# A change to a kernel

A Trainium2 kernel in Tile. Each change is traced through the code before it is run; then its result is given, and at the end why.

## The inputs

From the reference program:

~~~python
D_MODEL = 2048
BATCH = 1
SEQ = 256
DEPTH = 1
RET_HEADS = 4
RET_QK_DIM = 64
RET_V_DIM = 128
RET_WIDTH = RET_HEADS * RET_V_DIM
RET_CHUNK = 128
RET_COLS = 2 * RET_HEADS * RET_QK_DIM + 2 * RET_WIDTH
RWKV_HEADS = 8
RWKV_HEAD_DIM = 64
RWKV_WIDTH = RWKV_HEADS * RWKV_HEAD_DIM
RWKV_DECAY_RANK = 96
RWKV_A_RANK = 96
RWKV_GATE_RANK = 256
RWKV_GN_EPS = 64e-5
RWKV_COLS = 3 * RWKV_WIDTH + RWKV_DECAY_RANK + RWKV_A_RANK + RWKV_GATE_RANK
MOBA_HEADS = 8
MOBA_HEAD_DIM = 128
MOBA_WIDTH = MOBA_HEADS * MOBA_HEAD_DIM
MOBA_BLOCK = 256
MOBA_TOPK = 3
MOBA_Q_CHUNK = 32
MOBA_COLS = 3 * MOBA_WIDTH
NEG_INF = -1e30
MIX_WIDTH = RET_WIDTH + RWKV_WIDTH + MOBA_WIDTH
IN_COLS = RET_COLS + RWKV_COLS + MOBA_COLS
D_FF = 5632
CONV_WIDTH = 3
NORM_EPS = 1e-6
kernel_name = "hybrid_retention_rwkv7_moba_convffn_trunk"
_drawn_inputs = setup_inputs
def setup_inputs(seed: int = 0) -> dict:
    key = jax.random.key(seed)
    ks = jax.random.split(key, 24)
    D, L = D_MODEL, DEPTH
    f32 = jnp.float32
    def nrm(k, shape, scale):
        return jax.random.normal(k, shape, f32) * scale
    ratio = (jnp.arange(RWKV_WIDTH, dtype=f32) / (RWKV_WIDTH - 1)) ** 0.85
    return {
        "x": nrm(ks[0], (BATCH, SEQ, D), 1.0),
        "c": nrm(ks[1], (BATCH, D), 1.0),
        "w_in": nrm(ks[2], (L, D, IN_COLS), D ** -0.5),
        "w_out": nrm(ks[3], (L, MIX_WIDTH, D), MIX_WIDTH ** -0.5),
        "rwkv_mu": jax.random.uniform(ks[4], (L, RWKV_COLS), f32),
        "rwkv_w0": (-6.5 + 5.0 * ratio)[None, :] + nrm(ks[5], (L, RWKV_WIDTH), 0.1),
        "rwkv_w_up": nrm(ks[6], (L, RWKV_DECAY_RANK, RWKV_WIDTH), 0.1 * RWKV_DECAY_RANK ** -0.5),
        "rwkv_a0": nrm(ks[7], (L, RWKV_WIDTH), 0.1),
        "rwkv_a_up": nrm(ks[8], (L, RWKV_A_RANK, RWKV_WIDTH), RWKV_A_RANK ** -0.5),
        "rwkv_g_up": nrm(ks[9], (L, RWKV_GATE_RANK, RWKV_WIDTH), RWKV_GATE_RANK ** -0.5),
        "rwkv_k_k": 0.85 + nrm(ks[10], (L, RWKV_WIDTH), 0.05),
        "rwkv_k_a": 1.0 + nrm(ks[11], (L, RWKV_WIDTH), 0.05),
        "rwkv_r_k": -0.04 + nrm(ks[12], (L, RWKV_HEADS, RWKV_HEAD_DIM), 0.1),
        "rwkv_ln_w": 1.0 + nrm(ks[13], (L, RWKV_WIDTH), 0.05),
        "rwkv_ln_b": nrm(ks[14], (L, RWKV_WIDTH), 0.02),
        "w_ffn_up": nrm(ks[15], (L, D, 2 * D_FF), D ** -0.5),
        "ffn_conv_w": nrm(ks[16], (L, CONV_WIDTH, 2 * D_FF), CONV_WIDTH ** -0.5),
        "ffn_conv_b": nrm(ks[17], (L, 2 * D_FF), 0.02),
        "w_ffn_down": nrm(ks[18], (L, D_FF, D), D_FF ** -0.5),
        "w_ada": nrm(ks[19], (L, D, 6 * D), 0.5 * D ** -0.5),
        "b_ada": nrm(ks[20], (L, 6 * D), 0.02),
        "norm_mix": 1.0 + nrm(ks[21], (L, D), 0.05),
        "norm_ffn": 1.0 + nrm(ks[22], (L, D), 0.05),
        "norm_final": 1.0 + nrm(ks[23], (D,), 0.05),
    }
def setup_inputs(seed=0):
    import zlib
    import numpy as np
    out = dict(_drawn_inputs(seed))
    spreads = {}
    factors = {'rwkv_w_up': 64.0,
     'rwkv_a0': 8.0,
     'rwkv_k_k': 200.0,
     'rwkv_k_a': 8.0,
     'rwkv_ln_w': 64.0,
     'rwkv_ln_b': 200.0,
     'ffn_conv_b': 27.508,
     'norm_mix': 3.893,
     'norm_ffn': 10.114}
    for name, (base, spread) in spreads.items():
        noise = np.random.default_rng([zlib.crc32(name.encode()), seed]).standard_normal(out[name].shape)
        drawn = base * np.exp(spread * noise) if base else spread * noise
        out[name] = __import__('jax').numpy.asarray(drawn.astype(out[name].dtype))
    for name, factor in factors.items():
        out[name] = (out[name] * factor).astype(out[name].dtype)
    return out
~~~

## The kernel

This version passes the check below. Parts that the changes do not touch are left out, as marked.

~~~python
import math
import numpy as np
import concourse.bass as bass
import concourse.tile as tile
from concourse import mybir
F32 = mybir.dt.float32
F32R = mybir.dt.float32r
I32 = mybir.dt.int32
AF = mybir.ActivationFunctionType
OP = mybir.AluOpType
AX = mybir.AxisListType
T = 256
D = 2048
NF = 16
DFF = 5632
NP = DFF // 128
EPS = 1e-6
GN_EPS = 64e-5
S_TILES = [12, 13, 14, 15, 4, 5, 6, 7]
W_TILES = [0, 1, 2, 3, 8, 9, 10, 11]
R_TILES = list(range(16, 28))
M_TILES = list(range(28, 52))
VISITS = (28, 12, 14)
UP_BEGUN = (22, 8, 4)
def spread(*lists):
    keyed = [((i + 0.5) / len(a), n, x) for n, a in enumerate(lists) for i, x in enumerate(a)]
    return [x for _, _, x in sorted(keyed, key=lambda v: v[:2])]
def weight_order():
    order = {}
    def build(m, visits, nk):
        left = {}
        out = []
        for t, ks in visits:
            n = left.get(t, nk)
            left[t] = n - len(ks)
            part = (3 if left[t] == 0 else 0) if n == nk else (2 if left[t] == 0 else 1)
            out += [(t, k, k == ks[0], k == ks[-1], part) for k in ks]
        assert not any(left.values())
        order[m] = out
    out, done = [], {}
    def visit(t, upto):
        a = done.get(t, 0)
        done[t] = upto
        if upto > a:
            part = 3 if upto - a == NF else 0 if a == 0 else 2 if upto == NF else 1
            out.extend((t, k, k == a, k == upto - 1, part) for k in range(a, upto))
    for f in range(4):
        out += [(t, f, f == 0, False, 3) for t in S_TILES] + [(t, f, f == 0, f == 3, 0) for t in W_TILES]
    for t in W_TILES:
        done[t] = 4
    others = R_TILES + M_TILES
    n1, m2, m3 = VISITS
    phases = [[(t, 4) for t in spread(others[:12], others[12:n1])],
              spread([(t, 8) for t in others[n1:]], [(t, 8) for t in others[:m2]]),
              [(t, 12) for t in W_TILES + others[:m3]]]
    for g, visits in enumerate(phases):
        for i in range(4):
            f = 4 * g + 4 + i
            n = len(visits)
            for t, k in visits[n * i // 4:n * (i + 1) // 4]:
                visit(t, k)
            out += [(t, f, False, f == NF - 1, 3) for t in S_TILES]
    for t in W_TILES + others:
        visit(t, NF)
    order["in"] = out
    K = lambda a, b: list(range(4 * a, 4 * b))
    early, rest = K(0, 1) + K(2, 3), K(3, 4)
    build("out", [(t, early) for t in range(8)] + [(t, early + rest) for t in range(8, NF)]
          + [(t, rest + K(1, 2)) for t in range(8)] + [(t, K(1, 2)) for t in range(8, NF)], NF)
    pairs = []
    n = 0
    for b in UP_BEGUN:
        pairs.append(list(range(n, n + b)))
        n += b
    v = [(t, K(0, g + 1)) for g in range(3) for i in pairs[g] for t in (i, NP + i)]
    whole = list(range(n, NP))
    last = spread(*pairs) + whole
    for i in last:
        g = next((g for g in range(3) if i in pairs[g]), -1)
        v += [(t, K(g + 1, 4)) for t in (i, NP + i)]
    build("up", v, NF)
    build("down", [(t, last) for t in range(NF)], NP)
    return order, {i: n for n, i in enumerate(last)}
ORDER, RANK = weight_order()
VEC = {}
# ... lines 86 to 91 left out
NVEC = _n
CST = {}
_n = 0
for _name, _w in (("ident", 128), ("mean", 1), ("one", 1), ("sel", 2), ("d16", 2), ("par", 2), ("blk", 128),
                  ("mask", 256), ("ndist", 256)):
    CST[_name] = (_n, _w)
    _n += _w
NCST = _n
def constants():
    c = np.zeros((128, NCST), np.float64)
    p = np.arange(128)[:, None]
    i = np.arange(128)[None, :]
    def put(name, a):
        o, w = CST[name]
        c[:, o:o + w] = a
    put("ident", p == i)
    put("blk", p // 64 == i // 64)
    same = p // 32 == i // 32
    put("mask", np.concatenate([same & (p < i), same & (p <= i)], 1))
    own = np.where(p >= i, -(p - i), -1e30)
    put("ndist", np.concatenate([-(128 + p - i), own], 1))
    put("mean", 1.0 / D)
    put("one", 1.0)
    put("sel", p // 64 == np.arange(2)[None, :])
    put("d16", (p % 32) // 16 == np.arange(2)[None, :])
    put("par", p % 2 == np.arange(2)[None, :])
    dec = np.zeros((128, 4, 256))
    j = np.arange(128)[:, None]
    t = np.arange(256)[None, :]
    for h in range(4):
        lg = math.log1p(-(2.0 ** (-5 - h)))
        dec[:, h] = np.where(t >= j, np.exp(lg * np.maximum(t - j, 0)), 0.0) * 64 ** -0.5
    return c.astype(np.float32), dec.reshape(128, -1).astype(np.float32)
ADA = {"mix_shift": 0, "mix_gain": 16, "g1": 32, "ffn_shift": 48, "ffn_gain": 64, "g2": 80}
RAWB, EXTRA, CONVB, AHEAD = 3, 2, 3, 2
LATE_ADA = (16, 4, 4, 2, 0, 7, 9, 6)
EARLY = 6
WAITS = (8, 20, 24)
TASKS = 5
LEAD = ((112, 0), (145, 8), (152, 6), (164, 4), (172, 3), (186, 1))
def trunk(tc, A):
    nc = tc.nc
    V, S, PE, G = nc.vector, nc.scalar, nc.tensor, nc.gpsimd
    from contextlib import ExitStack
    ctx = ExitStack()
    def pool(name, bufs, **kw):
        return ctx.enter_context(tc.tile_pool(name=name, bufs=bufs, **kw))
    const = pool("const", 1)
    arena = pool("arena", 30)
    stream = pool("stream", 1)
    small = pool("small", 1)
    region = ctx.enter_context(ExitStack())
    extra = region.enter_context(tc.tile_pool(name="extra", bufs=EXTRA))
    mixer, tail = [], []
    def new_stage(pools, name, **kw):
        region.close()
        pools.append(region.enter_context(tc.tile_pool(name=name, reuse_waits="tile", **kw)))
    psum = pool("psum", 1, space=bass.MemoryType.PSUM)
    count = [0]
    def nm(s):
        count[0] += 1
        return f"{s}{count[0]}"
    def s4(name, dt=F32):
        return arena.tile([128, 4, T], dt, tag="s4", name=nm(name))
    def s2(name, dt=F32):
        return mixer[0].tile([128, 512], dt, tag="s2", name=nm(name), bufs=5)
    def s1(name, dt=F32):
        return mixer[0].tile([128, T], dt, tag="s1", name=nm(name), bufs=7)
    def tiny(name, w, dt=F32, bufs=4):
        return small.tile([128, w], dt, tag=f"t{w}", name=nm(name), bufs=bufs)
    alive = [0]
    def done(n=1):
        alive[0] -= n
    def bank(name="bg"):
        alive[0] += 1
        return psum.tile([128, 512], F32, tag="bg", name=nm(name), bufs=4)
    def flat(ap):
        return ap.rearrange("p a b -> p (a b)")
    def rsqrt(x, w):
        y = tiny("rsy", w)
        a = tiny("rsa", w)
        yi = y.bitcast(I32)
        V.tensor_scalar(yi, x.bitcast(I32), 1, None, op0=OP.logical_shift_right)
        V.tensor_scalar(yi, yi, -1.0, float(0x5F3759DF), op0=OP.mult, op1=OP.add)
        for _ in range(3):
            V.scalar_tensor_tensor(a, y, -0.5, y, op0=OP.mult, op1=OP.mult)
            V.tensor_tensor(a, a, x, op=OP.mult)
            V.scalar_tensor_tensor(y, a, 1.5, y, op0=OP.add, op1=OP.mult)
        return y
    cst = const.tile([128, NCST], F32, name="cst")
    vec = const.tile([128, NVEC], F32, name="vec")
    vsplit, csplit = VEC["cw0"][0], CST["blk"][0]
    S.dma_start(vec[:, 0:vsplit], A["vec"][:, 0:vsplit])
    S.dma_start(cst[:, 0:csplit], A["cst"][:, 0:csplit])
    def K(name, a=0, b=None):
        o, w = CST[name]
        return cst[:, o + a:o + (w if b is None else b)]
    def vv(name, i=0, n=1):
        o, _ = VEC[name]
        return vec[:, o + i:o + i + n]
    ident = K("ident")
    XT = [s4("x") for _ in range(4)]
    for g in range(4):
        nc.sync.dma_start(XT[g], A["xT"][:, 4 * g:4 * g + 4, :])
    def mix(a, b):
        out = []
        n = max(len(a), 1)
        j = 0
        for i, x in enumerate(a):
            out.append(x)
            want = (i + 1) * len(b) // n
            out += b[j:want]
            j = want
        return out + b[j:]
    def ada(kind, fs):
        return [("ada", p, f) for f in fs for p in ((kind,) if kind[0] == "g" else (kind + "_shift", kind + "_gain"))]
    blk = {m: [("w", m, b) for b in range(len(ORDER[m]) // 16)] for m in ORDER}
    win, out, up, down = (blk[m] for m in ("in", "out", "up", "down"))
    def begun(m, f):
        return next(n for n, o in enumerate(ORDER[m]) if o[1] >= f) // 16
    stream_items = []
    for f in range(4):
        stream_items += ada("mix", [f]) + win[f:f + 1]
    cut = [begun("in", f) for f in range(4, NF)]
    for f in range(4, NF):
        part = win[4 if f == 4 else cut[f - 5]:cut[f - 4]]
        stream_items += mix(part[:-1], ada("mix", [f])) + part[-1:]
    n_extra = len(stream_items)
    n_lead = len(stream_items) + len(win) - cut[-1] + 16
    late = ada("g1", range(NF)) + ada("ffn", range(NF))
    cut_up = [begun("up", 4 * g) for g in range(4)]
    parts = [(win[cut[-1]:], 0)] + [(out[n:n + 5], 0) for n in range(0, 20, 5)]
    parts += [(up[cut_up[g]:cut_up[g + 1]], 2) for g in range(3)]
    for n, (part, after) in zip(LATE_ADA, parts):
        n_part = len(part) - after
        stream_items += mix(part[:n_part], late[:n]) + part[n_part:]
        late = late[n:]
    cut = cut_up
    stream_items += mix(up[cut[3]:-2], ada("g2", range(4))) + up[-2:]
    stream_items += mix(down[:30], ada("g2", range(4, NF))) + down[30:]
    raws = []
    kinds = []
    chunks = []
    loaded = [0]
    consumed = [0]
    def lead():
        c = len(chunks)
        return next((n for end, n in LEAD if c < end), 0)
    def place(it):
        n = loaded[0]
        held = [kinds[i] for i in range(consumed[0], n)]
        if it[0] == "w" and n >= n_lead and held.count("arena") < lead():
            return "arena", [flat(s4("raw")) for _ in range(2)]
        if held.count("raw") + held.count("extra") < RAWB + EXTRA * (n < n_extra):
            if n < n_extra and n % 5 in (1, 3):
                return "extra", [extra.tile([128, 2048], F32, tag="raw", name=nm("raw"))]
            return "raw", [stream.tile([128, 2048], F32, tag="raw", name=nm("raw"), bufs=RAWB)]
        return None
    def pump():
        while loaded[0] < len(stream_items):
            it = stream_items[loaded[0]]
            got = place(it)
            if got is None:
                return
            kinds.append(got[0])
            raws.append(got[1])
            src = A["w_" + it[1]][it[2]] if it[0] == "w" else A["w_ada"][ADA[it[1]] + it[2]]
            w = 2048 // len(got[1])
            for i, r in enumerate(got[1]):
                nc.sync.dma_start(r, src[:, w * i:w * i + w])
            loaded[0] += 1
            if loaded[0] == 9:
                nc.sync.dma_start(cst[:, csplit:], A["cst"][:, csplit:])
                nc.sync.dma_start(vec[:, vsplit:], A["vec"][:, vsplit:])
    pump()
    silu_c = const.tile([128, 16], F32, name="silu_c")
    S.activation(silu_c, vv("c", 0, 16), AF.Silu)
    cb = const.tile([128, D], F32, name="cb")
    def ybank(name):
        return psum.tile([128, 512], F32, tag="y", name=nm(name), bufs=1)
    def mean_square(x):
        acc = None
        for g in range(4):
            sq = s4("sq")
            S.activation(sq, x[g], AF.Square)
            if acc is None:
                acc = sq
            else:
                V.tensor_tensor(acc, acc, sq, op=OP.add)
        V.tensor_tensor(acc[:, 0:2], acc[:, 0:2], acc[:, 2:4], op=OP.add)
        V.tensor_tensor(acc[:, 0], acc[:, 0], acc[:, 1], op=OP.add)
        ms = ybank("ms")
        for h in range(2):
            PE.matmul(ms[:, h:h + 1], acc[:, 0, 128 * h:128 * h + 128], K("mean"), start=(h == 0), stop=True,
                      skip_group_check=True)
        return ms
    def norm_bcast(ms, name):
        m = tiny("m", 2)
        V.tensor_scalar(m, ms[:, 0:2], EPS, None, op0=OP.add)
        r = rsqrt(m, 2)
        out = ybank(name)
        for h in range(2):
            PE.matmul(out[:, 128 * h:128 * h + 128], r[:, h:h + 1].to_broadcast([128, 128]), ident,
                      start=True, stop=True)
        return out
    XN = {"mix": XT}
    RS = {}
    def norm_scale(ms, kind):
        ps = norm_bcast(ms, "rs")
        RS[kind] = small.tile([128, T], F32, tag="rs", name="rs_" + kind)
        S.copy(RS[kind], ps[:, 0:T])
    ms = mean_square(XT)
    for g in range(4):
        ps = psum.tile([128, 512], F32, tag="bg", name=nm("cb"), bufs=4)
        for j in range(4):
            PE.matmul(ps[:, 128 * j:128 * j + 128], silu_c[:, 4 * g + j:4 * g + j + 1].to_broadcast([128, 128]), ident,
                      start=True, stop=True)
        S.copy(cb[:, 512 * g:512 * g + 512], ps)
    norm_scale(ms, "mix")
    mod = {n: const.tile([128, NF], F32, name=f"mod_{n}") for n in ADA}
    bias1 = const.tile([128, 96], F32, name="bias1")
    V.tensor_scalar(bias1, vv("b_ada", 0, 96), 1.0, None, op0=OP.add)
    H = {}
    known = {}
    def ada_block(p, f, raw):
        m = mod[p][:, f:f + 1]
        V.scalar_tensor_tensor(raw, raw, 1.0, cb, op0=OP.mult, op1=OP.mult, accum_out=m)
        if p[-4:] == "gain":
            V.scalar_tensor_tensor(m, m, bias1[:, ADA[p] + f:ADA[p] + f + 1], vv("norm_" + p[:3], f), op0=OP.add,
                                   op1=OP.mult)
            known[p[:3]] = f + 1
            if p[:3] in XN:
                h_tile(p[:3], f)
        else:
            V.tensor_tensor(m, m, vv("b_ada", ADA[p] + f), op=OP.add)
    def split(g, sl, src):
        if g not in MX:
            MX[g] = s4("mxhi", F32R), s4("mxlo", F32R)
        hi, lo = (flat(x)[:, sl] if isinstance(sl, slice) else x[:, :, sl[0]] for x in MX[g])
        S.copy(hi, src)
        V.tensor_tensor(lo, src, hi.bitcast(F32), op=OP.subtract)
    def h_tile(kind, f):
        g, j = f // 4, f % 4
        if g not in H:
            H[g] = s4("hhi", F32R), s4("hlo", F32R)
        hi, lo = H[g]
        gain, shift = (mod[kind + n][:, f:f + 1] for n in ("_gain", "_shift"))
        xn = small.tile([128, T], F32, tag="xn", name=nm("xn"), bufs=2)
        V.scalar_tensor_tensor(xn, XN[kind][g][:, j], gain, RS[kind], op0=OP.mult, op1=OP.mult)
        S.activation(hi[:, j], xn, AF.Identity, bias=shift)
        V.scalar_tensor_tensor(lo[:, j], xn, shift, hi[:, j].bitcast(F32), op0=OP.add, op1=OP.subtract)
    hooks = {}
    pos = [0]
    half_of = [0]
    def convert_until(c):
        while len(chunks) <= c and pos[0] < len(stream_items):
            it = stream_items[pos[0]]
            raw = raws[pos[0]]
            if it[0] == "ada":
                ada_block(it[1], it[2], raw[0])
            else:
                half = half_of[0]
                hi = stream.tile([128, 8, 128], F32R, tag="hi", name=nm("hi"), bufs=CONVB)
                lo = stream.tile([128, 8, 128], F32R, tag="lo", name=nm("lo"), bufs=CONVB)
                src = raw[half] if len(raw) == 2 else raw[0][:, 1024 * half:1024 * half + 1024]
                S.copy(flat(hi), src)
                V.tensor_tensor(flat(lo), src, flat(hi).bitcast(F32), op=OP.subtract)
                chunks.append((it[1], 16 * it[2] + 8 * half, hi, lo))
                half_of[0] = 1 - half
                if half_of[0]:
# ... lines 362 to 369 left out
    def group_tile(t):
        g = t // 4
        if g not in proj:
            proj[g] = s4(f"proj{g}_")
        return proj[g][:, t % 4]
    moba_tiles = {}
    def evac_in(t, part, ps):
        if t < 28:
            dst = group_tile(t)
            if ps.shape[-1] == 512:
                dst = proj[t // 4][:, t % 4:t % 4 + 2].rearrange("p a b -> p (a b)")
        else:
            if t // 4 not in moba_tiles:
                moba_tiles[t // 4] = s4("mb")
            dst = moba_tiles[t // 4][:, t % 4]
        if part in (0, 3):
            S.copy(dst, ps)
        else:
            V.tensor_tensor(dst, ps, dst, op=OP.add)
        if part == 2:
            if t == W_TILES[-1]:
                first_task[0] = (rwkv(), 0)
            if t == R_TILES[-1]:
                tasks.append((retention(), 0))
                hold.add(0)
            if t >= 28 and t % 3 == 0:
                tasks.append((moba((t - 28) // 3), 2))
    MX = {}
    finished = set()
    def retention():
# ... lines 400 to 405 left out
        ss = const.tile([128, 8], F32, name="ret_ss")
        O = s4("ret_o")
        Ov = O.rearrange("p a b -> p (a b)").rearrange("p (a b) -> p a b", a=8)
        yield 2
        for h in range(4):
            pb = slice(64 * (h % 2), 64 * (h % 2) + 64)
            q, k = q2k2[pb, h // 2], q2k2[pb, 2 + h // 2]
            sc = bank("ret_s")
            PE.matmul(sc[:, 0:256], k[:, 0:128], q, start=True, stop=True)
            PE.matmul(sc[:, 256:384], k[:, 128:256], q[:, 128:256], start=True, stop=True)
            vt = bank("ret_v")
            for j in range(2):
                PE.transpose(vt[:, 128 * j:128 * j + 128], vg[:, h, 128 * j:128 * j + 128], ident)
# ... lines 419 to 439 left out
        V.tensor_scalar(m, ss, EPS, None, op0=OP.add)
# ... lines 441 to 475 left out
        rs = tiny("rs", 2)
# ... lines 477 to 502 left out
    def rwkv():
        omu = const.tile([128, 16], F32, name="omu")
        V.tensor_scalar(omu, vv("mu", 0, 16), -1.0, 1.0, op0=OP.mult, op1=OP.add)
        oka = const.tile([128, 4], F32, name="oka")
        V.tensor_scalar(oka, vv("k_a", 0, 4), -1.0, 1.0, op0=OP.mult, op1=OP.add)
        wua = arena.tile([128, 2, 512], F32, tag="s4", name="wua")
        S.copy(wua[:, 0, 0:1], proj[3][:, 3, 0:1])
        G.dma_start(wua, A["wua"])
        gup = arena.tile([128, 2, 512], F32, tag="s4", name="gup")
        S.copy(gup[:, 0, 0:1], proj[3][:, 3, 0:1])
        G.dma_start(gup, A["g_up"])
        def shift(grp):
            x = proj[grp]
            m = s4("rwm")
            for j in range(4):
                t = 4 * grp + j
                S.activation(m[:, j], x[:, j], AF.Copy, scale=omu[:, t:t + 1])
                V.scalar_tensor_tensor(m[:, j, 1:], x[:, j, 0:T - 1], vv("mu", t), m[:, j, 1:],
                                       op0=OP.mult, op1=OP.add)
            return m
# ... lines 523 to 580 left out
        while 0 not in finished:
# ... lines 582 to 584 left out
        PC = const.tile([128, 4, 8], F32, name="pc")
        R = [arena.tile([128, 8, 128], F32, tag="s4", name=f"R{h}") for h in range(2)]
        vT, bT, kT = (arena.tile([128, 2, 512], F32, tag="s4", name=n) for n in ("vT", "bT", "kT"))
# ... lines 588 to 645 left out
        X = {}
        YV = arena.tile([128, 2, 512], F32, tag="s4", name="yv")
# ... lines 648 to 699 left out
        for n in (2, 4, 8):
            for m, b in enumerate(range(0, 16, 2 * n)):
                lo, up = slice(b, b + n), slice(b + n, b + 2 * n)
                tv = tmp[:, n ** 3 * m:n ** 3 * (m + 1)].rearrange("p (c j k) -> p c j k", c=n, j=n)
                pv = pr[:, n * n * m:n * n * (m + 1)].rearrange("p (c j) -> p c j", c=n)
                V.tensor_tensor(tv, adv[:, None, up, lo].to_broadcast([128, n, n, n]),
                                xv[:, lo, None, lo].to_broadcast([128, n, n, n]), op=OP.mult)
                V.tensor_reduce(pv, tv, axis=AX.X, op=OP.add)
            for m, b in enumerate(range(0, 16, 2 * n)):
                lo, up = slice(b, b + n), slice(b + n, b + 2 * n)
                tv = tmp[:, n ** 3 * m:n ** 3 * (m + 1)].rearrange("p (c i j) -> p c i j", c=n, i=n)
                pv = pr[:, n * n * m:n * n * (m + 1)].rearrange("p (c j) -> p c j", c=n)
                V.tensor_tensor(tv, xv[:, up, up].rearrange("p j i -> p i j")[:, None].to_broadcast([128, n, n, n]),
                                pv[:, :, None, :].to_broadcast([128, n, n, n]), op=OP.mult)
                V.tensor_reduce(xv[:, lo, up], tv, axis=AX.X, op=OP.add)
            yield
# ... lines 716 to 722 left out
        bd = [arena.tile([128, 8, 128], F32, tag="s4", name=f"bd{h}") for h in range(2)]
# ... lines 724 to 733 left out
        for h in range(2):
            for g in range(2):
                y = bank("y")
                for e in range(4):
                    hd = 4 * g + e
                    PE.matmul(y[:, 128 * e:128 * e + 128], bd[h][:, hd], R[h][:, hd], start=(e == 0), stop=True,
                              skip_group_check=True)
                yield
                y1 = s2("y1")
                S.activation(y1, y, AF.Copy, scale=K("d16", 0, 1))
                yield 1
                zp = bank("zp")
                for e in range(4):
                    PE.matmul(zp[:, 128 * e:128 * e + 128], X[h, g][:, e, 0:128], y1[:, 128 * e:128 * e + 128],
# ... lines 748 to 753 left out
                for e in range(4):
                    hd = 4 * g + e
                    PE.matmul(y[:, 128 * e:128 * e + 128], bd[h][:, hd], z1[:, 128 * e:128 * e + 128], start=False,
                              stop=True, skip_group_check=True)
                yield
                S.copy(R[h][:, 4 * g:4 * g + 4], y.rearrange("p (a b) -> p a b", a=4))
                done()
                yield 1
            mt = bank("mt")
            for f in range(4):
                m = s1("m1c")[:, 0:128]
# ... lines 765 to 770 left out
        U = arena.tile([128, 2, 512], F32, tag="s4", name="U")
        sb = mixer[0].tile([128, 4, 128], F32, name="sb")
        pcs = mixer[0].tile([128, 4, 128], F32, name="pcs")
        V.memset(sb, 0.0)
        mixed = s4("mix_rwkv")
        for h in range(2):
            y = psum.tile([128, 512], F32, tag="y", name=f"yps{h}", bufs=1)
            for hd in range(8):
                cs = slice(64 * hd, 64 * hd + 64)
                PE.matmul(y[:, cs], ident, YV[:, h, cs], start=(hd == 0), stop=False, skip_group_check=True)
            yield 2
            for q in range(4):
# ... lines 783 to 787 left out
                if c > 0:
                    ups = bank("u")
                    for f in range(4):
                        PE.matmul(ups[pb, 128 * f:128 * f + 128], M1[:, f, ts], sb[:, f], start=True, stop=True)
                    for f in range(4):
                        PE.matmul(y[pb, 128 * f:128 * f + 128], Rt[:, f, ts], sb[:, f], start=False, stop=False,
                                  skip_group_check=True)
                if c < 7:
                    sp = bank("sp")
                    for f in range(4):
                        fs = slice(128 * f, 128 * f + 128)
                        PE.matmul(sp[:, fs], kT[pb, h, fs], vT[pb, h, fs], start=(f == 0), stop=False,
                                  skip_group_check=True)
                if c > 0:
                    V.tensor_tensor(uu, ups[pb].rearrange("p (a b) -> p a b", a=8), u0, op=OP.add)
                    done()
                    if c < 7:
                        for f in range(4):
                            S.activation(pcs[:, f], sb[:, f], AF.Copy, scale=PC[:, f, c:c + 1])
                else:
                    V.tensor_copy(uu, u0)
                yield
                if c < 7:
                    for f in range(4):
                        fs = slice(128 * f, 128 * f + 128)
                        PE.matmul(sp[:, fs], bT[pb, h, fs], U[pb, h, fs], start=False, stop=True,
                                  skip_group_check=True)
                    spv = sp.rearrange("p (a b) -> p a b", a=4)
                    for e in range(2):
                        eb = slice(64 * e, 64 * e + 64)
                        es = slice(64 * e, 64 * e + 64)
                        if c > 0:
                            V.tensor_tensor(sb[eb, :, es], spv[eb, :, es], pcs[eb, :, es], op=OP.add)
                        else:
                            V.tensor_copy(sb[eb, :, es], spv[eb, :, es])
                    done()
                yield 2 * (q < 3)
            for hd in range(8):
                PE.matmul(y[:, 64 * hd:64 * hd + 64], X[h, hd // 4][:, hd % 4, 128:256],
                          U[:, h, 64 * hd:64 * hd + 64], start=False, stop=True, skip_group_check=True)
            yield
            y8 = y.rearrange("p (a b) -> p a b", a=8)
            mean = tiny("mean", 8)
            V.tensor_reduce(mean, y8, axis=AX.X, op=OP.add)
            V.tensor_scalar(mean, mean, -1.0 / 64, None, op0=OP.mult)
            yc = s2("yc")
            yc8 = yc.rearrange("p (a b) -> p a b", a=8)
            V.tensor_tensor(yc8, y8, mean[:, :, None].to_broadcast([128, 8, 64]), op=OP.add)
            sq = s2("sq")
            S.activation(sq, yc, AF.Square, scale=0.125)
            yield
            var = tiny("var", 8)
            V.tensor_reduce(var, sq.rearrange("p (a b) -> p a b", a=8), axis=AX.X, op=OP.add)
            V.tensor_scalar(var, var, GN_EPS, None, op0=OP.add)
            rstd = rsqrt(var, 8)
            V.tensor_tensor(yc8, yc8, rstd[:, :, None].to_broadcast([128, 8, 64]), op=OP.mult)
            yield 1
            yt = bank("yt")
            for f in range(4):
                PE.transpose(yt[:, 128 * f:128 * f + 128], yc[:, 128 * f:128 * f + 128], ident)
            yield
            sl = slice(128 * h, 128 * h + 128)
            for f in range(4):
                dst = mixed[:, f, sl]
                V.scalar_tensor_tensor(dst, yt[:, 128 * f:128 * f + 128], vv("ln_w", f), bv[:, f, sl],
                                       op0=OP.mult, op1=OP.add)
                V.scalar_tensor_tensor(dst, dst, vv("ln_b", f), gate[:, f, sl], op0=OP.add, op1=OP.mult)
            done()
            split(1, (sl,), mixed[:, :, sl])
            yield
        finished.add(1)
    x1 = []
    def step(t):
        try:
            need = next(t)
            return (t, need or 0)
        except StopIteration:
            return None
    def run_tasks(n):
        for i in range(n):
            head = first_task[0]
            if head and alive[0] + head[1] <= 3 and (i % 2 == 0 and not hold - finished or not tasks):
                first_task[0] = step(head[0])
                continue
            for i, (t, need) in enumerate(tasks):
                if alive[0] + need <= 3:
                    break
            else:
                if head and alive[0] + head[1] <= 3:
                    first_task[0] = step(head[0])
                continue
            tasks.pop(i)
            again = step(t)
            if again:
                tasks.append(again)
    def run_until(ready):
        while not ready():
            run_tasks(1)
    def out_start():
        for g in range(4):
            x = s4("x1")
            S.copy(x[:, 0, 0:1], mod["g1"][:, NF - 1:])
            G.dma_start(x, A["xT"][:, 4 * g:4 * g + 4, :])
            x1.append(x)
        for g in (0, 2):
            run_until(lambda: g in finished)
    def wait_for(g):
        run_until(lambda: g in finished)
    def evac_out(t, part, ps):
        dst = x1[t // 4][:, t % 4]
        V.scalar_tensor_tensor(dst, ps, mod["g1"][:, t:t + 1], dst, op0=OP.mult, op1=OP.add)
        if part == 2:
            if t:
                norm_sum()
            norm_acc(t, dst)
    norm = {}
    def norm_acc(t, x):
        sq = small.tile([128, T], F32, tag="xn", name=nm("nsq"), bufs=2)
        S.activation(sq, x, AF.Square)
        norm.setdefault("sq", []).append(sq)
    def norm_sum(last=False):
        while len(norm["sq"]) > (not last):
            t = norm["n"] = norm.get("n", -1) + 1
            if t == 0:
                norm["ps"] = psum.tile([128, 512], F32, tag="y", name=nm("nps"), bufs=1)
            sq = norm["sq"].pop(0)
            for h in range(2):
                PE.matmul(norm["ps"][:, h:h + 1], sq[:, 128 * h:128 * h + 128], K("mean"), start=(t + h == 0),
                          stop=(t == NF - 1), skip_group_check=True)
    XG = []
    c0 = const.tile([128, 2 * EARLY], F32, name="c0")
    def ffn_early():
        new_stage(tail, "tail", bufs=4)
        hi, lo = (tail[0].tile([128, 4, T + 2], F32R, tag="gt", name=n) for n in ("xghi", "xglo"))
        XG.extend((hi, lo))
        gain, shift = mod["ffn_gain"], mod["ffn_shift"]
        for f in range(4):
            S.activation(hi[:, f, 0:T], x1[0][:, f], AF.Copy, scale=gain[:, f:f + 1])
            V.scalar_tensor_tensor(lo[:, f, 0:T], x1[0][:, f], gain[:, f:f + 1], hi[:, f, 0:T].bitcast(F32),
                                   op0=OP.mult, op1=OP.subtract)
        sh = shift[:, 0:4, None].to_broadcast([128, 4, 2])
        S.copy(hi[:, :, T:], sh)
        V.tensor_tensor(lo[:, :, T:], sh, hi[:, :, T:].bitcast(F32), op=OP.subtract)
    def ffn_start():
        norm_sum(True)
        norm_scale(norm["ps"], "ffn")
        XN["ffn"] = x1
        H.clear()
        for f in range(known["ffn"]):
            hooks.setdefault(first_up + H_LAG + f // 2, []).append(lambda f=f: h_tile("ffn", f))
    def scale_early():
        for i in range(EARLY // 2):
            V.tensor_tensor(UP[i], UP[i], RS["ffn"][:, None, :].to_broadcast([128, 4, T]), op=OP.mult)
    GT = {}
    uv = {}
    UP = {}
    def evac_up(t, part, ps):
        i = t % NP
        if part == 0:
            if i // 2 not in UP:
                UP[i // 2] = s4("up")
            S.copy(UP[i // 2][:, 2 * (i % 2) + t // NP], ps[:, 0:T])
            if i < EARLY:
                S.copy(c0[:, 2 * i + t // NP:2 * i + t // NP + 1], ps[:, T:T + 1])
                if i == EARLY - 1 and t >= NP:
                    scale_early()
            return
        if part < 3:
            sb = UP[i // 2][:, 2 * (i % 2) + t // NP]
            if i < EARLY:
                j = 2 * i + t // NP
                V.scalar_tensor_tensor(sb, ps, c0[:, j:j + 1], sb, op0=OP.add, op1=OP.add)
            else:
                V.tensor_tensor(sb, ps, sb, op=OP.add)
            ps = sb
        u = tail[0].tile([128, T], F32, tag="u", name=nm("u"), bufs=5)
        S.activation(u, ps, AF.Identity, scale=vv("cw2", t), bias=vv("cb", t))
        V.scalar_tensor_tensor(u[:, 1:], ps[:, 0:T - 1], vv("cw1", t), u[:, 1:], op0=OP.mult, op1=OP.add)
        V.scalar_tensor_tensor(u[:, 2:], ps[:, 0:T - 2], vv("cw0", t), u[:, 2:], op0=OP.mult, op1=OP.add)
        if t < NP:
            uv[t] = u
            return
        S.activation(u, u, AF.Silu)
        v = uv.pop(i)
        V.tensor_tensor(v, v, u, op=OP.mult)
        g, j = RANK[i] // 4, RANK[i] % 4
        if g not in GT:
            first = lambda n: tail[0].tile([128, 4, T], F32R, tag="gt", name=nm(n))
            GT[g] = (first("ghi"), first("glo")) if g < 2 else (s4("ghi", F32R), s4("glo", F32R))
        hi, lo = GT[g]
        S.copy(hi[:, j], v)
        V.tensor_tensor(lo[:, j], v, hi[:, j].bitcast(F32), op=OP.subtract)
    def evac_down(t, part, ps):
        dst = x1[t // 4][:, t % 4]
        V.scalar_tensor_tensor(dst, ps, mod["g2"][:, t:t + 1], dst, op0=OP.mult, op1=OP.add)
        if t == 0:
            norm["acc"] = small.tile([128, T], F32, tag="rs", name="final_sq")
            S.activation(norm["acc"], dst, AF.Square)
        else:
            sq = small.tile([128, T], F32, tag="xn", name=nm("nsq"), bufs=2)
            S.activation(sq, dst, AF.Square)
            V.tensor_tensor(norm["acc"], norm["acc"], sq, op=OP.add)
        S.activation(dst, dst, AF.Copy, scale=vv("norm_final", t))
    def finish():
        ps = bank("ms")
        for h in range(2):
            PE.matmul(ps[:, h:h + 1], norm["acc"][:, 128 * h:128 * h + 128], K("mean"), start=(h == 0), stop=True,
                      skip_group_check=True)
        rs = norm_bcast(ps, "rs3")
        for g in range(4):
            V.tensor_tensor(x1[g], x1[g], rs[:, None, 0:T].to_broadcast([128, 4, T]), op=OP.mult)
            nc.sync.dma_start(A["outT"][:, 4 * g:4 * g + 4, :], x1[g])
    def operands(m, k):
        src = H if m in ("in", "up") else MX if m == "out" else GT
        if m == "down":
            k = RANK[k]
        hi, lo = src[k // 4]
        return hi[:, k % 4], lo[:, k % 4]
    evac = {"in": evac_in, "out": evac_out, "up": evac_up, "down": evac_down}
    n_chunks = sum(len(w) for w in ORDER.values()) // 8
    H_LAG = 2
    first_mix = next(n for n, o in enumerate(ORDER["in"]) if o[4] == 2) // 8 + 1
    first_out = len(ORDER["in"]) // 8
    first_up = first_out + len(ORDER["out"]) // 8
    first_down = first_up + len(ORDER["up"]) // 8
    hooks.setdefault(first_mix, []).append(lambda: new_stage(mixer, "mixer", bufs=1))
    hooks.setdefault(first_out, []).append(out_start)
    hooks.setdefault(first_out + WAITS[0], []).append(lambda: wait_for(3))
    hooks.setdefault(first_out + WAITS[1], []).append(lambda: wait_for(1))
    hooks.setdefault(first_out + WAITS[2], []).append(ffn_early)
    hooks.setdefault(first_up, []).append(ffn_start)
    opened, both, pair, turn = {}, {}, [None], [0]
    for c in range(n_chunks):
        convert_until(c + AHEAD)
        for f in hooks.pop(c, []):
            f()
        m, base, whi, wlo = chunks[c]
        ready = []
        for j in range(8):
            t, k, first, last, part = ORDER[m][base + j]
            if first:
                spare = c >= first_up
                turn[0] += 1
                if m == "in" and k == 0 and t in S_TILES + W_TILES:
                    if t % 2 == 0:
                        tag, n = ("bg", 4) if t in S_TILES else ("mm", 3) if t != W_TILES[-2] else ("y", 1)
                        pair[0] = psum.tile([128, 512], F32, tag=tag, name=nm("pair"), bufs=n)
                    both[t] = pair[0]
                    opened[t] = pair[0][:, T * (t % 2):T * (t % 2) + T]
                elif spare and turn[0] % 2:
                    opened[t] = psum.tile([128, 512], F32, tag="bg", name=nm("mm"), bufs=4)
                else:
                    opened[t] = psum.tile([128, 512], F32, tag="mm", name=nm("mm"), bufs=3)
            early = m == "up" and t % NP < EARLY and k < 4
            ps = opened[t][:, 0:T + 2] if early else opened[t][:, 0:T]
            hi, lo = (x[:, k] for x in XG) if early else operands(m, k)
            two = t in both
            PE.matmul(ps, whi[:, j], hi, start=first and not (two and t % 2), stop=False, skip_group_check=two)
            PE.matmul(ps, whi[:, j], lo, start=False, stop=False, skip_group_check=two)
            PE.matmul(ps, wlo[:, j], hi, start=False, stop=last, skip_group_check=two)
            if last:
                del opened[t]
                if not two:
                    ready.append((t, part, ps))
                elif t % 2:
                    ready.append((t - 1, part, both.pop(t)))
                    del both[t - 1]
        for t, part, ps in ready:
            evac[m](t, part, ps)
        run_tasks(TASKS)
    finish()
    ctx.close()
_INS = ["vec", "cst", "dec", "xT", "w_ada", "w_in", "w_out", "w_up", "w_down", "wua", "g_up"]
def layouts(inputs):
    f = {k: np.asarray(v) for k, v in inputs.items()}
    fm = lambda a: np.ascontiguousarray(a.reshape(-1, 128).T)
    a = {}
    a["xT"] = np.ascontiguousarray(f["x"][0].T.reshape(NF, 128, T).transpose(1, 0, 2))
    mu = np.zeros((16, 128), np.float32)
    m0 = f["rwkv_mu"][0]
# ... lines 1068 to 1089 left out
    def cut(w, order, kt):
        n = w.shape[1] // 128
        t = w.reshape(kt, 128, n, 128)
        ks = np.array([o[1] for o in order])
        ts = np.array([o[0] for o in order])
        blocks = t[ks, :, ts, :].reshape(-1, 16, 128, 128)
        return np.ascontiguousarray(blocks.transpose(0, 2, 1, 3)).reshape(-1, 128, 2048)
# ... lines 1097 to 1104 left out
    p[:, 3584:] = q
    a["w_in"] = cut(p, ORDER["in"], NF)
    a["w_out"] = cut(f["w_out"][0], ORDER["out"], NF)
    a["w_up"] = cut(f["w_ffn_up"][0], ORDER["up"], NF)
    a["w_down"] = cut(f["w_ffn_down"][0], ORDER["down"], NP)
    return a
def kernel(**inputs):
    import concourse.bacc as bacc
    from concourse.bass_utils import run_bass_kernel_spmd
    nc = bacc.Bacc("TRN2", target_bir_lowering=False, num_devices=1)
    arrays = layouts(inputs)
    A = {n: nc.dram_tensor(n, arrays[n].shape, F32, kind="ExternalInput").ap() for n in _INS}
    A["outT"] = nc.dram_tensor("outT", (128, NF, T), F32, kind="ExternalOutput").ap()
    with tile.TileContext(nc) as tc:
        trunk(tc, A)
    r = run_bass_kernel_spmd(nc, [arrays], core_ids=[0])
    o = np.asarray(r.results[0]["outT"])
    return np.ascontiguousarray(o.transpose(2, 1, 0)).reshape(1, T, D)
~~~

## The check

Each version is built for the chip and then run in the instruction-level simulator with its race detector on. The run must end, and the outputs must be finite and agree with the reference within bounds. A version can fail by a data race, a semaphore race, a deadlock, NaN or inf, wrong values, a read of memory that it has not written, or a refusal by the build. The simulator fills memory that was never written with NaN and refuses most reads of bytes that still belong to an earlier tile. Tile gives a tile its slot at its first write; tiles of one tag take their slots in the order in which the code first writes them, while other ready work may be reordered; a deadlock over slots is found when the kernel is built.

## Change 1, to the kernel above

~~~diff
--- before.py
+++ after.py
@@ -897,23 +897,21 @@
         dst = x1[t // 4][:, t % 4]
         V.scalar_tensor_tensor(dst, ps, mod["g1"][:, t:t + 1], dst, op0=OP.mult, op1=OP.add)
         if part == 2:
-            if t:
-                norm_sum()
             norm_acc(t, dst)
     norm = {}
     def norm_acc(t, x):
-        sq = small.tile([128, T], F32, tag="xn", name=nm("nsq"), bufs=2)
-        S.activation(sq, x, AF.Square)
-        norm.setdefault("sq", []).append(sq)
-    def norm_sum(last=False):
-        while len(norm["sq"]) > (not last):
-            t = norm["n"] = norm.get("n", -1) + 1
-            if t == 0:
-                norm["ps"] = psum.tile([128, 512], F32, tag="y", name=nm("nps"), bufs=1)
-            sq = norm["sq"].pop(0)
-            for h in range(2):
-                PE.matmul(norm["ps"][:, h:h + 1], sq[:, 128 * h:128 * h + 128], K("mean"), start=(t + h == 0),
-                          stop=(t == NF - 1), skip_group_check=True)
+        if t == 0:
+            norm["acc"] = small.tile([128, T], F32, tag="rs", name=nm("acc"))
+            S.activation(norm["acc"], x, AF.Square)
+        else:
+            sq = small.tile([128, T], F32, tag="xn", name=nm("nsq"), bufs=2)
+            S.activation(sq, x, AF.Square)
+            V.tensor_tensor(norm["acc"], norm["acc"], sq, op=OP.add)
+    def norm_mean(ps):
+        for h in range(2):
+            PE.matmul(ps[:, h:h + 1], norm["acc"][:, 128 * h:128 * h + 128], K("mean"), start=(h == 0), stop=True,
+                      skip_group_check=True)
+        return ps
     XG = []
     c0 = const.tile([128, 2 * EARLY], F32, name="c0")
     def ffn_early():
@@ -929,8 +927,7 @@
         S.copy(hi[:, :, T:], sh)
         V.tensor_tensor(lo[:, :, T:], sh, hi[:, :, T:].bitcast(F32), op=OP.subtract)
     def ffn_start():
-        norm_sum(True)
-        norm_scale(norm["ps"], "ffn")
+        norm_scale(norm_mean(ybank("nps")), "ffn")
         XN["ffn"] = x1
         H.clear()
         for f in range(known["ffn"]):
@@ -980,19 +977,10 @@
     def evac_down(t, part, ps):
         dst = x1[t // 4][:, t % 4]
         V.scalar_tensor_tensor(dst, ps, mod["g2"][:, t:t + 1], dst, op0=OP.mult, op1=OP.add)
-        if t == 0:
-            norm["acc"] = small.tile([128, T], F32, tag="rs", name="final_sq")
-            S.activation(norm["acc"], dst, AF.Square)
-        else:
-            sq = small.tile([128, T], F32, tag="xn", name=nm("nsq"), bufs=2)
-            S.activation(sq, dst, AF.Square)
-            V.tensor_tensor(norm["acc"], norm["acc"], sq, op=OP.add)
+        norm_acc(t, dst)
         S.activation(dst, dst, AF.Copy, scale=vv("norm_final", t))
     def finish():
-        ps = bank("ms")
-        for h in range(2):
-            PE.matmul(ps[:, h:h + 1], norm["acc"][:, 128 * h:128 * h + 128], K("mean"), start=(h == 0), stop=True,
-                      skip_group_check=True)
+        rs = norm_bcast(norm_mean(bank("ms")), "rs3")
         rs = norm_bcast(ps, "rs3")
         for g in range(4):
             V.tensor_tensor(x1[g], x1[g], rs[:, None, 0:T].to_broadcast([128, 4, T]), op=OP.mult)
~~~

### Trace

1. The hunks, in the diff's order.
   - `evac_out` drops its `norm_sum()` call. `norm_acc(t, dst)` stays.
   - `norm_acc` is rewritten. It now has an SBUF accumulator `norm["acc"]` (`small`, tag `rs`, one slot) and an `sq` tile (tag `xn`, two slots), joined by a VectorE add.
   - `norm_sum` and its `nps` bank are removed. `norm_mean(ps)` does two matmuls into columns 0 and 1 of the bank it is given.
   - `ffn_start` calls `norm_scale(norm_mean(ybank("nps")), "ffn")`, using tag `y` with one bank.
   - `evac_down` calls `norm_acc(t, dst)` in place of the inline code.
   - `finish` loses `ps = bank("ms")` and its two matmuls. It gains `rs = norm_bcast(norm_mean(bank("ms")), "rs3")`, and the context line `rs = norm_bcast(ps, "rs3")` stays after it.

2. `evac_out`: does `norm["acc"]` exist before anything adds to it? The "out" visits close with part 2 in the order t = 0..7, then 8..15. At t = 0 the accumulator is created by `S.activation(norm["acc"], x, AF.Square)`. At t = 1, 7 and 15 an `sq` is squared and added. Each `sq` has exactly one writer and one reader, so two slots rotate. The sum covers all 16 tiles, and `K("mean")` holds 1/2048, so the mean is the intended one.

3. Slot of tag `rs`: the tiles are first written in the order rs_mix, acc, rs_ffn, then acc again. The readers of rs_mix are the `h_tile("mix", f)` calls. They produce the operands of "in" and are therefore written before "out" closes a tile. In `norm_scale`, `norm_bcast` is issued first, and `S.copy(RS[kind], ps[:, 0:T])` is the first write of rs_ffn. By then the last accessors of acc are the matmuls of `norm_mean`, which depend on nothing held by rs_ffn. No cycle forms.
   - The third change of owner comes at t = 0 of "down". The readers of rs_ffn are `h_tile("ffn", f)` and `scale_early`, both of which belong to "up". That closes too.

4. Tag `y`: at `first_up` the last user of the bank was `rwkv`, and `wait_for(1)` at first_out + 20 drains it. `nps` is written by two matmuls. The flags are start True for h = 0, then False for h = 1. By the Trainium skill's PSUM page, the first clears the written bits of the bank and the second overwrites where its bit is clear. The bank is then read by `V.tensor_scalar(m, ms[:, 0:2], ...)`. Only after that does `norm_bcast` write its own `y` tile, whose inputs need that read alone. The chain goes forward.

5. `evac_down`: at t = 0, `if t == 0` replaces `norm["acc"]` with a fresh tile, so the FFN sum is not carried over. Tiles 1..15 are added. `S.activation(dst, dst, AF.Copy, scale=vv("norm_final", t))` follows the square of the same `dst`, both on ScalarE, and Tile tracks that dependence. This matches the removed lines.

6. `finish`, first line: `bank("ms")` is tag `bg`. `norm_mean` fills its columns 0 and 1, and `norm_bcast` gives a correct `rs`. Nothing reads this `rs`, because the next line rebinds the name.

7. `finish`, second line: `rs = norm_bcast(ps, "rs3")`. Who defines `ps` here? The local assignment was removed. Does Python stop with an unbound name? `finish` is nested in `trunk`, and `trunk` assigns `ps` in its own body, in the `cb` loop, in `ps = opened[t][:, 0:T + 2] if early else opened[t][:, 0:T]`, and in `for t, part, ps in ready:`. The name therefore resolves to `trunk`'s variable. There is no build error from the name.

8. Which tile is it? "down" has 16 × 44 = 704 entries, or 88 chunks. The last chunk holds the final eight k of t = 15. Its last `ps` is `opened[15][:, 0:T]`, and `ready` holds the same view. `norm_bcast` therefore takes columns 0 and 1 of the raw down projection of feature tile 15, at tokens 0 and 1.
   - Is that read legal? The bank was written with first = True and all 44 k. `norm_mean(bank("ms"))` opens at most one further `bg` tile out of four slots, and no later `mm` tile exists. The bank still belongs to the tile read. Its release must follow all its accessors, this read included. No stale-slot refusal and no unwritten read follow from it.
   - Do the two `norm_bcast` calls fight over `y`? The first `out` has only writers and is released after them, and then the second takes the bank. The small tiles of width 2 (`m`, `rsy`, `rsa`, twice) rotate through four slots with finished users. No deadlock results.

9. The values that follow. `m` is the raw projection + 1e-6 in 256 places (128 features × 2 tokens), and nothing makes it positive. With `norm_ffn` scaled by about 10, u and v are of order ten and the gated products of order tens or more. `w_ffn_down` in a fan-in scale keeps the outputs at that order, with both signs.

10. `rsqrt` on a negative entry, taking x = -16, bits 0xC1800000. The logical shift right by 1 gives 0x60C00000. Then 0x5F3759DF - 0x60C00000 = -0x188A621, whose bits are 0xFE7759DF up to fp32 rounding. As a float that is about -8e37. `V.scalar_tensor_tensor(a, y, -0.5, y, ...)` squares it, and the fp32 result overflows to -inf. Multiplying by x = -16 gives +inf, and adding 1.5 and multiplying by y gives -inf. The later rounds keep it infinite.
   - Does a milder entry escape? With |x| below about 0.23 the integer is positive and y stays tiny and finite. That would need all 256 values to be positive or that small, which outputs of order ten with mixed signs do not give.

11. Spread to the outputs: `PE.matmul(out[...], r[:, h:h + 1].to_broadcast([128, 128]), ident, ...)` sums r[k] × ident[k, n] over k. One infinite r[k] meets zeros in every other column, and inf × 0 is NaN. Every column gets NaN, and `V.tensor_tensor(x1[g], x1[g], rs[...])` carries it to every output tile.

12. Left-out lines: part of the `VEC` table, `convert_until`, `retention`, `moba`, `rwkv` and `layouts`, among others, is not printed, and none of them touches `norm` or `finish` as far as the printed calls show. The accumulator rewrite closes in steps 2 to 5. The one fault is the leftover `norm_bcast(ps, "rs3")`, which reads a raw projection in place of the mean square. It would give wrong values in any case, and the negative entries make it inf and NaN first, on every schedule. The forecast is a failure by NaN or inf.

Verdict before the run: it produces NaN or inf (chance of passing: 2 in 100).

### Result

The version produced NaN or inf.

~~~text
NonfiniteError: rsy2000_15107 has 3 nan elements, 1.171875%
~~~

## Trying a fix

Steps 7 to 10 found it: `rsy2000_15107` fits the [128, 2] `rsy` of the leftover `norm_bcast(ps, "rs3")`, 3 of 256 being 1.171875%. Step 10 missed that inputs between about -0.93 and -0.23 give NaN seeds. The leftover line must go.

~~~diff
--- before.py
+++ after.py
@@ -982,5 +982,4 @@
     def finish():
         rs = norm_bcast(norm_mean(bank("ms")), "rs3")
-        rs = norm_bcast(ps, "rs3")
         for g in range(4):
             V.tensor_tensor(x1[g], x1[g], rs[:, None, 0:T].to_broadcast([128, 4, T]), op=OP.mult)
~~~

The remaining call feeds `rsqrt` the mean of squares plus 1e-6, so every entry is positive and the seed finite. `finish` then does what it did before the change. The remaining risk lies in the new accumulator: one more owner of the single `rs` slot, and `nps` written in one place. Both orders run forward, and the sum covers all 16 tiles, so a pass is very likely. Chance of passing: 95 in 100.

The patched version passed the check.

The pass confirms that the program ends with finite, agreeing outputs once the second call is gone. It does not show that the NaN came from the seed band of the try, and the patched version was not run on a chip. The patch cures the fault and gives up no part of the change and no overlap. The accumulator's hunks passed together; none was run alone. The printed code shows no further place to mend.

## Why change 1 failed

The rule that decides the case comes from the code: this `rsqrt` needs a positive input, because its seed is taken from the bits, sign included. Before the change `finish` bound its own `ps`, filled with a mean of squares, and that binding hid `trunk`'s variable. On a chip the leftover call would likewise normalise by the wrong quantity (not run there).

The trace in hindsight. The cause reached is the real one, and the patched version bears it out. Steps 7 and 8 decided it, by resolving `ps` to `trunk`'s loop variable and thus to the raw projection of tile 15. The x = -16 arithmetic in step 10 and the counts of 704 entries and 88 chunks hold when recomputed.

Step 10 treated overflow and left out the band in which the seed itself is NaN. The message names `rsy` with NaN. The overflow of step 10 leaves -inf in `rsy`, not NaN, and the inf × 0 of step 11 arises only in the bank written after it, so the code puts the three entries in that band.

Step 9 estimated the magnitude without computing it; three hits in a band that narrow fit a spread of tens. The failing run got as far as a filled `rsy`, which settles the doubt about an unbound name. The pass agrees with steps 2 to 5 on the accumulator.

To carry over. When an edit folds a local assignment into a call inside a nested Python function, look for later uses of the old name: an enclosing function may bind the same name to another tile, so the kernel builds and reads the wrong data.
